# A change to a kernel

A Trainium2 kernel in Tile. Each change is traced through the code before it is run; then its result is given, and at the end why.

## The inputs

From the reference program:

~~~python
D_MODEL = 1024
BATCH = 1
SEQ = 512
DEPTH = 2
CTX_LEN = 256
GRID_W = 64
HEAD_DIM = 64
MIX_DIM = D_MODEL
NORM_EPS = 1e-6
RWKV_HEADS = D_MODEL // 4 // HEAD_DIM
RWKV_DIM = RWKV_HEADS * HEAD_DIM
RWKV_W_LORA = 64
RWKV_A_LORA = 64
RWKV_G_LORA = 128
RWKV_COLS = 3 * RWKV_DIM + 2 * RWKV_W_LORA + 2 * RWKV_A_LORA + RWKV_G_LORA
RWKV_GN_EPS = 64e-5
MLA_HEADS = D_MODEL // 2 // HEAD_DIM
MLA_NOPE = 64
MLA_ROPE = 32
MLA_V = HEAD_DIM
MLA_QK = MLA_NOPE + MLA_ROPE
MLA_Q_RANK = D_MODEL // 2
MLA_KV_RANK = D_MODEL // 4
MLA_DIM = MLA_HEADS * MLA_V
MLA_COLS = MLA_Q_RANK + MLA_KV_RANK + MLA_ROPE
Q_BLOCK = 128
ROPE_BASE = 10000.0
MLSTM_HEADS = D_MODEL // 4 // HEAD_DIM
MLSTM_QK = HEAD_DIM // 2
MLSTM_V = HEAD_DIM
MLSTM_DIM = MLSTM_HEADS * MLSTM_V
MLSTM_CHUNK = 64
GATE_SOFTCAP = 15.0
MLSTM_COLS = 2 * MLSTM_HEADS * MLSTM_QK + 2 * MLSTM_DIM + 4 * MLSTM_HEADS
IN_COLS = RWKV_COLS + MLA_COLS + MLSTM_COLS
FFN_HIDDEN = -(-8 * D_MODEL // (3 * 256)) * 256
~~~

The reference program's inputs, by name, type and shape:

~~~text
x: float32 [1, 512, 1024]
c: float32 [1, 1024]
ctx: float32 [1, 256, 1024]
c_ctx: float32 [1024]
mod_w: float32 [2, 1024, 6144]
mod_b: float32 [2, 6144]
norm1_g: float32 [2, 1024]
norm2_g: float32 [2, 1024]
w_in: float32 [2, 1024, 2736]
w_out: float32 [2, 1024, 1024]
ffn_w_in: float32 [2, 1024, 5632]
ffn_w_out: float32 [2, 2816, 1024]
rwkv_mu: float32 [2, 1152]
rwkv_w0: float32 [2, 2, 256]
rwkv_w2: float32 [2, 2, 64, 256]
rwkv_a0: float32 [2, 2, 256]
rwkv_a2: float32 [2, 2, 64, 256]
rwkv_g2: float32 [2, 128, 256]
rwkv_k_k: float32 [2, 256]
rwkv_k_a: float32 [2, 256]
rwkv_r_k: float32 [2, 4, 64]
rwkv_ln_g: float32 [2, 256]
rwkv_ln_b: float32 [2, 256]
mla_q_norm_g: float32 [2, 512]
mla_w_uq: float32 [2, 512, 768]
mla_kv_norm_g: float32 [2, 256]
mla_w_ukv: float32 [2, 256, 1024]
mla_q_qknorm_g: float32 [2, 96]
mla_k_qknorm_g: float32 [2, 96]
mlstm_conv_w: float32 [2, 3, 256]
mlstm_conv_b: float32 [2, 256]
mlstm_i_b: float32 [2, 2, 4]
mlstm_f_b: float32 [2, 2, 4]
mlstm_norm_g: float32 [2, 256]
~~~

## The kernel

This version passes the check below. Parts that the changes do not touch are left out, as marked.

~~~python
import math
from contextlib import ExitStack
from itertools import chain
import numpy as np
import concourse.bass as bass
import concourse.tile as tile
from concourse import mybir
from concourse._compat import with_exitstack
F32 = mybir.dt.float32
F32R = mybir.dt.float32r
I32 = mybir.dt.int32
AF = mybir.ActivationFunctionType
ALU = mybir.AluOpType
AX = mybir.AxisListType
PSUM = bass.MemoryType.PSUM
LZ = 3
GATES = (13, 13)
REST = ((15, 13, 14, 9, 10, 11, 12, 16, 17, 18, 19, 20, 21, 8), (15, 16, 17, 18, 19, 13, 14, 9, 10, 11, 12, 20, 21, 8),
        (13, 14, 15, 9, 10, 11, 12, 16, 17, 18, 19, 8, 20, 21))
KNOB = ('g0g0', 'a1v0')
AHEAD = 3
QN = 2
EB = 6
POST = (0, 0, 0, 0, 0)
POSTA = (1, 1, 1, 1, 1, 1, 1, 0)
YS = 0
FI = 3
MP = ((0, .4), (-1, 0))
HEN = (1, 0, 0)
PACE = ((-1, 0), (-14.2, 2.9))
DRAM = bass.MemoryType.DRAM
P = 128
D = 1024
KD = D // P
TL, TC = 512, 256
T = TL + TC
NT = T // P
DEPTH = 2
FH = 2816
KF = FH // P
PARTS = (8, 7, 7)
EPS = 1e-6
GN_EPS = 64e-5
CDEC = 0.5 * math.exp(-0.5)
QK_SCALE = 96.0 ** -0.5
MAGIC = float(0x5F3759DF)
N_IN = 22
COLS = {}
# ... lines 49 to 54 left out
N_COL = _n
MOD_PE = [m for k in range(5) for m in (k, KD + k)]
MOD_DVE = [(0, m) for m in range(48) if m not in MOD_PE] + [(1, m) for m in range(48)]
FIRST = (0, 1, 2, 5, 3, 6, 4, 7)
def constants():
    f = np.float32
    c = {}
    i = np.arange(P)
    ident = np.eye(P, dtype=f)
    c["c_id"] = np.stack([ident, ident[::-1]], 1)
    c["c_sel"] = np.concatenate([np.ones((P, 1), f), (i[:, None] // 64 == np.arange(2)).astype(f)], 1)
    s, t = np.arange(64)[:, None], np.arange(64)[None, :]
    masks = np.zeros((2, 2, P, 2, 64), f)
    for d in range(2):
# ... lines 69 to 75 left out
    c["c_maskn"] = np.tile(-0.5 * (s > t), (2, 1)).astype(f)
    lev = [(s // l == t // l) & (s % l < l // 2) & (t % l >= l // 2) for l in (32, 64)]
    c["c_lev"] = np.tile(np.stack(lev, 1), (2, 1, 1)).astype(f)
    c["c_pmk"] = np.stack([(i % 4 == 2 * (i // 32 % 2) + h) for h in range(2)], 1).astype(f)
    c["c_hrow"] = (np.arange(4)[:, None, None] == 2 * np.arange(2)[None, :, None] + i[None, None, :] // 64).astype(f)
    c["c_kb"] = np.stack([np.where(i // 64 == j, -0.5, 1.0) for j in range(2)], 1).astype(f)
    c["c_r64"] = np.tile((np.arange(256) % 64 != 0).astype(f), (P, 1))
    j, q = i[:, None], i[None, :]
    c["c_tri"] = np.stack([(j <= q), (j >= q)], 1).astype(f)
    c["c_qsel"] = (i[:, None] // 32 == np.arange(4)).astype(f)
    inv = np.power(f(10000.0), -np.arange(8, dtype=f) / f(8))
    tok = np.arange(TL)
    ang = np.concatenate([(tok // 64).astype(f)[:, None] * inv, (tok % 64).astype(f)[:, None] * inv], 1)
    cos, sin = np.cos(ang).astype(f), np.sin(ang).astype(f)
    rope = np.concatenate([cos, cos, -sin, sin], 1)
    c["c_rope"] = rope.reshape(4, P, 64).transpose(1, 0, 2).copy()
# ... lines 92 to 96 left out
    def cm(w, width=P):
        *b, K, M = w.shape
        w = w.reshape(*b, K // P, P, M // width, width)
        n = len(b)
        return np.ascontiguousarray(w.transpose(*range(n), n + 2, n + 1, n, n + 3))
    def km(w):
        *b, K, M = w.shape
        n = len(b)
        return np.ascontiguousarray(w.reshape(*b, K // P, P, M).transpose(*range(n), n + 1, n, n + 2))
# ... lines 106 to 117 left out
    def heads(v, axis):
        s = v.shape
        v = v.reshape(*s[:axis], 2, 2, 64, *s[axis + 1:])
        return np.swapaxes(v, axis, axis + 1).reshape(s)
# ... lines 122 to 140 left out
    row = np.concatenate([a["mla_q_qknorm_g"][:, 64:], a["mla_k_qknorm_g"][:, 64:], gb], 1)
# ... lines 142 to 149 left out
def trunk(ctx, tc, I, out, dbg=None):
    nc = tc.nc
    pe, ve, ac, gp, sp = nc.tensor, nc.vector, nc.scalar, nc.gpsimd, nc.sync
    cst = ctx.enter_context(tc.tile_pool(name="cst", bufs=1))
    wp = ctx.enter_context(tc.tile_pool(name="wp", bufs=2))
    hp = ctx.enter_context(tc.tile_pool(name="hp", bufs=8))
    sm = ctx.enter_context(tc.tile_pool(name="sm", bufs=2))
    dr = ctx.enter_context(tc.tile_pool(name="dr", bufs=1, space=DRAM))
    def dump(name, ap):
        if dbg is not None and name in dbg:
            gp.dma_start(out=dbg[name], in_=ap)
    def const(name, pool=None):
        t = (pool or cst).tile(list(I[name].shape), F32, name=name, tag=name, bufs=1)
        sp.dma_start(out=t, in_=I[name])
        return t
    cT = const("cT")
    modb = const("mod_b")
    cols = const("cols")
    idj = const("c_id")
    sel = const("c_sel")
    ident, flip = idj[:, 0], idj[:, 1]
    ones1, hsel = sel[:, 0:1], sel[:, 1:3]
    one128 = cst.tile([P, P], F32, name="one128")
    gp.memset(one128, 1.0)
    def col(l, name, j=0, n=1):
        a = COLS[name][0] + j
        return cols[:, l, a:a + n]
    def rsqrt(dst, src, w, tag):
        t = sm.tile([P, 24], F32, name="nwt" + tag, bufs=1)[:, :w]
        ve.tensor_scalar(dst.bitcast(I32), src.bitcast(I32), -0.5, MAGIC, ALU.mult, ALU.add)
        ve.tensor_tensor(t, dst, dst, ALU.mult)
        ve.tensor_tensor(t, t, src, ALU.mult)
        ve.scalar_tensor_tensor(t, t, -10.0 / 3, t, ALU.add, ALU.mult)
        ve.scalar_tensor_tensor(dst, t, 5.0, dst, ALU.add, ALU.mult)
        ve.tensor_tensor(t, dst, dst, ALU.mult)
        ve.scalar_tensor_tensor(t, t, -0.5 * 9 / 64 * 3 / 8, src, ALU.mult, ALU.mult)
        return ve.scalar_tensor_tensor(dst, t, 1.5 * 3 / 8, dst, ALU.add, ALU.mult)
    def split(hi, lo, src, en=ve):
        ac.activation(hi, src, AF.Copy)
        return en.tensor_tensor(lo, src, hi.bitcast(F32), ALU.subtract)
    def weight(src, k, m, en=ve):
        raw = wp.tile([P, 1024], F32, name="wr", bufs=2)[:, :k * m].rearrange("p (k m) -> p k m", m=m)
        hi = wp.tile([P, 1024], F32R, name="wh", bufs=2)[:, :k * m].rearrange("p (k m) -> p k m", m=m)
        lo = wp.tile([P, 1024], F32R, name="wl", bufs=2)[:, :k * m].rearrange("p (k m) -> p k m", m=m)
        sp.dma_start(out=raw, in_=src)
        split(hi, lo, raw, en)
        return hi, lo
    def pages(n, order=None):
        t = {k: hp.tile([P, 2, T], F32R, name="hpage") for k in order or range(n)}
        return [(t[k][:, 0], t[k][:, 1]) for k in range(n)]
    def mm3(o, a, b, start, stop):
        pe.matmul(o, a[0], b[0], start=start, stop=False)
        pe.matmul(o, a[0], b[1], start=False, stop=False)
        pe.matmul(o, a[1], b[0], start=False, stop=stop)
    KORD = (0, 1, 6, 7, 2, 3, 4, 5)
    def spans(nt):
        return ((0, TL), (TL, nt)) if nt > TL else ((0, nt),)
    def gemm(pool, parts, act, ranges, order=None):
        kl = [(h, lo, j, k0 + j) for h, lo, k0 in parts for j in order or range(h.shape[1])]
        for a, b in ranges:
            ps = pool.tile([P, 512], F32, name="gm")[:, :b - a]
            for i, (h, lo, j, k) in enumerate(kl):
                for n, (x, y) in enumerate(((h, 0), (h, 1), (lo, 0))):
                    pe.matmul(ps, x[:, j], act[k][y][:, a:b], start=(i == 0 and n == 0),
                              stop=(i == len(kl) - 1 and n == 2))
            yield ps, a, b
    def gemm_both(pools, ws, act, order):
        o = [[(f()[:, :b - a], a, b) for f, (a, b) in zip(fs, spans(T))] for fs in pools]
        for i, k in enumerate(order):
            for ps, ((h, lo, _),) in zip(o, ws):
                for n, (x, y) in enumerate(((h, 0), (h, 1), (lo, 0))):
                    for p, a, b in ps:
                        pe.matmul(p, x[:, k], act[k][y][:, a:b], start=(i == 0 and n == 0),
                                  stop=(i == KD - 1 and n == 2))
        return o
    sc = cst.tile([P, KD, 2], F32, name="sc")
# ... lines 226 to 228 left out
    mods = [cst.tile([P, 48, 2], F32, name=f"mod{l}") for l in range(DEPTH)]
    gains = [cst.tile([P, 2, KD, 2], F32, name=f"gain{l}") for l in range(DEPTH)]
    def mod_pe(k, wk, bufs, pool):
        w = wk.tile([P, KD, 2 * P], F32, name="wm", bufs=bufs)
        sp.dma_start(out=w, in_=I["mod_p"][k])
        pt = pool.tile([P, 512], F32, name="mps", bufs=2)
# ... lines 235 to 237 left out
        row = wk.tile([2, 2 * P], F32, name="mrow")
# ... lines 239 to 246 left out
    def silu_rows(wk, pm):
        cb = wk.tile([P, 2, D], F32, name="cB", bufs=1)
        t = wk.tile([P, 2, D], F32, name="cT2", bufs=1)
        for s in range(2):
            for j in range(0, KD, 4):
                ps = pm.tile([P, 512], F32, name="psm")
                for i in range(4):
                    pe.transpose(ps[:, i * P:(i + 1) * P], sc[:, j + i, s:s + 1].to_broadcast([P, P]), ident)
                ac.activation(cb[:, s, j * P:(j + 4) * P], ps, AF.Copy)
        return cb, t
    def mod_dve(l, m, cb, t, wk, bufs):
        w = wk.tile([P, D], F32, name="wd", bufs=bufs)
        md = sp.dma_start(out=w, in_=I["mod_d"][MOD_DVE.index((l, m))])
        for s in ((1, 0) if l == 0 or m < 16 else (0,)):
            ve.tensor_tensor_reduce(out=t[:, s], in0=w, in1=cb[:, s], scale=1.0, scalar=modb[:, l, m:m + 1],
                                    op0=ALU.mult, op1=ALU.add, accum_out=mods[l][:, m, s:s + 1])
        return md
    def gain(l, which, a=0, b=KD):
        n = 1 if l == DEPTH - 1 and which == 1 else 2
        s = mods[l][:, 24 * which + 8 + a:24 * which + 8 + b, :n]
        g = col(l, ("g1", "g2")[which], a, b - a).unsqueeze(2).to_broadcast([P, b - a, n])
        ve.scalar_tensor_tensor(gains[l][:, which, a:b, :n], s, 1.0, g, ALU.add, ALU.mult)
    def norm_stat(acc, X, k, a, b, tmp, en):
        if k == 0:
            ac.activation(acc[:, a:b], X[:, k, a:b], AF.Square)
        else:
            sq = tmp.tile([P, 512], F32, name="sq")[:, :b - a]
            ac.activation(sq, X[:, k, a:b], AF.Square)
            en.tensor_tensor(acc[:, a:b], acc[:, a:b], sq, ALU.add)
    def norm_scale(acc, rng, pm, tag="ss", bufs=1):
        a0 = rng[0][0]
        w = (rng[-1][1] - a0) // P
        ss = pm.tile([P, 512], F32, name=tag, bufs=bufs)
        for n in range(w):
            pe.matmul(ss[:, n:n + 1], acc[:, a0 + n * P:a0 + n * P + P], ones1, start=True, stop=True)
        rs = sm.tile([P, 8], F32, name="rs")[:, :w]
        ms = sm.tile([P, 8], F32, name="ms")[:, :w]
# ... lines 284 to 286 left out
        for a, b in rng:
            bc = pm.tile([P, 512], F32, name="psm")[:, :b - a]
# ... lines 289 to 293 left out
    def norm_page(l, which, X, h, bc, k, a, b, tmp):
        s = int(a >= TL)
        u = tmp.tile([P, 512], F32, name="hu", bufs=3)[:, :b - a]
        ve.tensor_tensor(u, X[:, k, a:b], bc, ALU.mult)
        ac.activation(u, u, AF.Identity, bias=mods[l][:, 24 * which + k, s:s + 1],
                      scale=gains[l][:, which, k, s:s + 1])
        split(h[k][0][:, a:b], h[k][1][:, a:b], u, (ve, gp)[k % 2])
    zs = [dr.tile([N_IN - 8, P, T], F32, name=f"zs{l}") for l in range(DEPTH)]
    ktd = dr.tile([8, 96, T], F32, name="ktd")
    qtd = dr.tile([8, 96, T], F32, name="qtd")
    xs = dr.tile([P, KD, TL], F32, name="xs")
    def in_weight(l, m):
        return [(*weight(I["w_in"][l, m], KD, P), 0)]
    def pads(z):
        for i in (0, 513, 770):
            gp.memset(z[:, i:i + 1], 0.0)
    def shift(t, z, u, c, n):
        e = 769 if n > TL else 512
        ve.tensor_tensor(u[:, :e], z[:, 0:e], z[:, 2:e + 2], ALU.add)
        for a, b in ((0, TL), (TL, n)):
            if b > a:
                o = a + (a > 0)
                i = ve.scalar_tensor_tensor(t[:, a:b], u[:, o:o + b - a], c, t[:, a:b], ALU.mult, ALU.add)
        return i
    ORDER = ((4, 5, 0, 1, 2, 3), (5, 4, 3, 2, 1, 0))
    WK = [(p, j, slice(64 * j, 64 * j + 64), slice(64 - 64 * j, 128 - 64 * j)) for p in range(2) for j in range(2)]
    def joint(a0, a1):
        return bass.AP(tensor=a0.tensor, offset=a0.offset,
                       ap=[list(a0.ap[0]), [a1.offset - a0.offset, 2]] + [list(x) for x in a0.ap[1:]])
    def rwkv_in(l, ctx_out, h, rp, rq, tp, pm, pc, early, each):
        nt = T if ctx_out else TL
        der = rp.tile([P, 24], F32, name="der")
# ... lines 326 to 331 left out
        vt, yt = (rp.tile([P, 2, T], F32, name=n) for n in ("vt", "yt"))
        rr, kx, kk = (rq.tile([P, 2, T], F32, name=n) for n in ("rr", "kx", "kk"))
        wa = [q.tile([P, T], F32, name="wa") for q in (rp, rq)]
        vx = tp.tile([P, 2, T], F32, name="vx", bufs=1)
        dst = [rr[:, 0], rr[:, 1], kx[:, 0], kx[:, 1], vx[:, 0], vx[:, 1], *wa]
        ks, kr = (rp.tile([P, 24], F32, name=n) for n in ("ks", "kr"))
        vt = vt[:, :, :].rearrange("p a (n b) -> p (a n) b", b=256)
        def keys():
            ssk = pm.tile([P, 512], F32, name="psm")[:, :24].rearrange("p (n h) -> p n h", h=4)
            for p in range(2):
                sq = tp.tile([P, T], F32, name="zk")
# ... lines 343 to 347 left out
            krr = tp.tile([P, T], F32, name="zk")[:4]
            for a, b in ((0, 4), (4, 6)):
                pk = pm.tile([P, 512], F32, name="psm")
# ... lines 351 to 353 left out
            for p in range(2):
                for a, b in ((0, 512), (512, T)):
                    bc = pm.tile([P, 512], F32, name="psm")[:, :b - a]
# ... lines 357 to 359 left out
        def values():
            for n in range(NT):
                ps = pm.tile([P, 512], F32, name="psm")
                for p in range(2):
                    pe.transpose(ps[:, p * P:(p + 1) * P], vx[:, p, n * P:(n + 1) * P], ident)
                ac.activation(vt[:, n], ps[:, :256], AF.Copy)
        for m in (2, 3, 4, 5, 6, 7, 0, 1):
            n = nt if m in (0, 1) else T
            z = tp.tile([P, 772], F32, name="zp")
# ... lines 369 to 374 left out
            u = tp.tile([P, 772], F32, name="zu")
# ... lines 376 to 386 left out
        bs = rp.tile([P, NT, 4], F32, name="bs")
        psb = pm.tile([P, 512], F32, name="psm")[:, :24].rearrange("p (n h) -> p n h", h=4)
        for p in range(2):
            rk = tp.tile([P, T], F32, name="zk")
# ... lines 391 to 396 left out
    def rwkv_scan(l, ctx_out, data, wk, rs, pm, pc):
        rr, kx, kk, vt, yt, wa, bs, der = data
        hw = wk.tile([P, 8], F32, name="hw", bufs=1)
        ve.tensor_scalar(hw, cols[:, l, COLS["w0"][0]:COLS["a0"][1]], 0.5, None, ALU.mult)
        lora = wk.tile([P, 2, 256], F32, name="lora", bufs=1)
# ... lines 402 to 404 left out
        S = rs.tile([P, 2, 2, 64], F32, name="st")
        gp.memset(S, 0.0)
        flat = lambda ap: ap.rearrange("p a b -> p (a b)")
        el = lambda: wk.tile([P, 2, 2, P], F32, name="el", bufs=4)
        q64 = lambda n, **k: wk.tile([P, 2, 2, 2, 64], F32, name=n, **k)
        f8 = lambda t: t[:, :, :, :, :].rearrange("p d a c b -> p (d a c) b")
        flat8 = lambda t: t[:, :, :, :, :].rearrange("p d a c b -> p (d a c b)")
        ps512 = lambda: pm.tile([P, 512], F32, name="psm")
        v8 = lambda t: t.rearrange("p (q b) -> p q b", b=64)
        b8 = lambda m: m.unsqueeze(1).to_broadcast([P, 8, 64])
        def prep(nd, has_y):
            tok = [slice(n * P, (n + 1) * P) for n in nd]
            both = lambda t: joint(t[:, :, tok[0]], t[:, :, tok[1]])
            def lowrank(i):
                t = el()
                ps = [ps512()[:, :256].rearrange("p (a t) -> p a t", a=2) for d in range(2)]
                for p in range(2):
                    for d in range(2):
                        hr = slice(64 * d, 64 * d + 64)
                        pe.matmul(ps[d][:, p], lora[hr, i, p * P:(p + 1) * P], wa[i][hr, tok[d]], start=True, stop=True)
                for d in range(2):
                    for p in range(2):
                        c = 4 * i + 2 * d + p
                        ac.activation(t[:, d, p], ps[d][:, p], AF.Tanh, scale=0.5, bias=hw[:, c:c + 1])
                return t
# ... lines 430 to 439 left out
            ex = wk.tile([P, 2, 2, 2, 65], F32, name="ex", bufs=1)
# ... lines 441 to 446 left out
            wl = rs.tile([P, 2, 2, 2], F32, name="wl", bufs=2)
# ... lines 448 to 458 left out
            pr = rs.tile([P, 2, 2, 2, 2, 64], F32, name="pr")
            kb = wk.tile([P, 2, 2, 2, 2, 64], F32, name="kb", bufs=1)
# ... lines 461 to 480 left out
            U = q64("ntr", bufs=1)
            ve.tensor_tensor(f8(U), pnv, b8(maskn), ALU.mult)
            nq = 2 if has_y else 1
            av = wk.tile([P, 2, 2, 2, 2, 64], F32, name="av", bufs=1)
            ar = rs.tile([P, 2, 2, 2, 2, 64], F32, name="ar")
# ... lines 486 to 499 left out
            kt = rs.tile([P, 2, 2, 2, 2, 64], F32, name="kt")
# ... lines 501 to 508 left out
            vu = rs.tile([P, 2, 2, 2, 2, 64], F32, name="vu")
# ... lines 510 to 513 left out
            x1 = rs.tile([P, 2, 2, 2, 64], F32, name="x1", bufs=1)
# ... lines 515 to 521 left out
            tb = lambda: wk.tile([P, 16, 2, 16], F32, name="tb", bufs=1)
# ... lines 523 to 526 left out
            N = wk.tile([P, 16, 16], F32, name="nb", bufs=1)
            X = wk.tile([P, 16, 16], F32, name="xb", bufs=1)
# ... lines 529 to 534 left out
            tm = wk.tile([P, 512], F32, name="iz", bufs=1)
# ... lines 536 to 541 left out
            W = wk.tile([P, 8, 8], F32, name="wb", bufs=1)
# ... lines 543 to 548 left out
            MT, M = q64("imt"), q64("im")
# ... lines 550 to 554 left out
            def each(x, y):
                o = pm.tile([P, 512], F32, name="inv")
                for q, (d, p, c) in enumerate(dpc):
                    a, b = (x, y) if not isinstance(x, tuple) else (x[d], y[d])
                    for j in range(2):
                        hr = slice(64 * j, 64 * j + 64)
                        i = pe.matmul(v8(o)[hr, q], a[hr, d, p, c], b[hr, d, p, c], start=True, stop=True)
                marks.append(i)
                return o
            pz = each(U, M)
            Z = q64("iz", bufs=1)
# ... lines 566 to 571 left out
            Z = q64("iz", bufs=1)
            ve.tensor_tensor(f8(Z), v8(pz), b8(lev[:, 1]), ALU.mult)
            p1 = each((MT2, Z), (Z, MT2))
            mf = rs.tile([P, 2, 2, 2, 64], F32, name="mf", bufs=1)
# ... lines 576 to 579 left out
        def scan(nd, has_y, pr, ar, kt, vu, x1, mf, wl):
# ... lines 581 to 584 left out
            for e in range(2):
                cd = (e, 1 - e)
                pA = pc.tile([P, 2, 2, 2, 64], F32, name="pA")
                pB = pc.tile([P, 2, 2, 2, 64], F32, name="pB")
                for d, p, j, hr in dpj:
                    pe.matmul(pA[hr, 0, d, p], pr[hr, d, p, cd[d], 0], S[hr, d, p], start=True, stop=True)
                xsb = rs.tile([P, 2, 2, 64], F32, name="xsb", bufs=1)
# ... lines 592 to 600 left out
                S2 = rs.tile([P, 2, 2, 64], F32, name="st")
# ... lines 602 to 615 left out
                S = S2
# ... lines 617 to 621 left out
    def rwkv_post(l, ctx_out, data, y, wk, psum):
        rr, kx, kk, vt, yt, wa, bs, der = data
        nn = (T if ctx_out else TL) // P
        g2 = wk.tile([P, 256], F32, name="g2", bufs=1)
        sp.dma_start(out=g2, in_=I["g2"][l])
        n_ = nn * P
        z = wk.tile([P, 772], F32, name="gz", bufs=1)
# ... lines 629 to 636 left out
        u = wk.tile([P, 772], F32, name="gu", bufs=1)
# ... lines 638 to 641 left out
        half = lambda: wk.tile([P, 256], F32, name="ph", bufs=3)
        st = wk.tile([P, 3, NT, 4], F32, name="pst", bufs=1)
# ... lines 644 to 679 left out
    LAT_ONLY = (8, 9, 10, 11, 12, 16, 20, 21)
    def in_rest(l, ctx_out, h, krt, wk, pool, marks):
        for at, m in enumerate(REST[int(KNOB[l][3])]):
            if at == GATES[l]:
                yield
            i = int(PACE[l][0] + PACE[l][1] * at)
            with behind(marks[i:i + 1] if i >= 0 else ()):
                in_tile(l, ctx_out, h, krt, wk, pool, m)
    def in_tile(l, ctx_out, h, krt, wk, pool, m):
        if True:
            n = TL if (not ctx_out and m in LAT_ONLY) else T
            for ps, a, b in gemm(pool, in_weight(l, m), h, spans(n)):
                z = wk.tile([P, 512], F32, name="ze", bufs=2)[:, :b - a]
# ... lines 693 to 696 left out
                pt = pool.tile([P, 512], F32, name="gm")[:, :(b - a) // P * 48].rearrange("p (n c) -> p n c", c=48)
# ... lines 698 to 700 left out
    def page(wk, l, m, n, tag, **kw):
        t = wk.tile([P, 772], F32, name=tag, **kw)[:, :n]
        sp.dma_start(out=t, in_=zs[l][m - 8, :, :n])
        return t
    def latent(l, tiles, gname, n, wk, pool):
        ss = pool.tile([P, 512], F32, name="gm")[:, :8]
# ... lines 707 to 722 left out
        ms = sm.tile([P, 8], F32, name="ms")[:, :nn]
        rs = sm.tile([P, 8], F32, name="r" + gname, bufs=1)[:, :nn]
# ... lines 725 to 727 left out
    def mla_up(l, ctx_out, lat, wk, pm, krt, post, marks):
        steps = iter(POST)
        def fill():
            for _ in range(next(steps, 0)):
                next(post, None)
# ... lines 733 to 735 left out
        rows = wk.tile([P, 64], F32, name="rows", bufs=1)
        sp.dma_start(out=rows, in_=I["rows"][:, l, 0:64])
        units = 0
        def up(act, wt, n, M):
            nonlocal units
            ps = pm.tile([P, 512], F32, name="up")[:, :M]
            i = int(MP[l][0] + units * MP[l][1])
            units += 1
            for k in range(len(act)):
              with behind(marks[i:i + 1] if i >= 0 else ()):
                mm3(ps, [x[:, n * P:(n + 1) * P] for x in act[k]], wt[k], k == 0, k == len(act) - 1)
            return ps
        def up_weight(name, K, a, b):
            wt = []
            for k in range(0, K, 2):
                hi, lo = weight(I[name][l, :, k:k + 2, a:b], 2, b - a)
                wt += [(hi[:, i], lo[:, i]) for i in range(2)]
            return wt
        rt = wk.tile([P, 2, 4, 64], F32, name="rt", bufs=1)
# ... lines 755 to 760 left out
        def rotate(t, i, n0, n1, H):
            m = min(n1, 4) - n0
            if m > 0:
                v, f = t[:, :m], rt[:, i, n0:n0 + m]
                b = wk.tile([P, 4, 4, 32], F32, name="rb", bufs=1)[:, :m, :H]
# ... lines 766 to 775 left out
        def by_channel(src, H, dst, n, h0):
            for a in range(0, H, 4):
                ps = pm.tile([P, 512], F32, name="bc")
                for h in range(4):
                    pe.transpose(ps[:96, h * P:(h + 1) * P], src[:, a + h], ident)
                t = wk.tile([96, 4, P], F32, name="stg", bufs=3)
                ac.activation(t, ps[:96, :512].rearrange("p (h b) -> p h b", b=P), AF.Copy)
                sp.dma_start(out=dst[h0 + a:h0 + a + 4, :, n * P:(n + 1) * P].rearrange("h c t -> c h t"), in_=t)
        def heads(act, r, wt, n0, n1, H, w, extra, dst, h0):
            t = wk.tile([P, 2, 8, 96], F32, name="kn")
            t = t[:, :, :, :].rearrange("p n h c -> p (n h) c")[:, :(n1 - n0) * H]
            t = t.rearrange("p (n h) c -> p n h c", h=H)
            st = wk.tile([P, 2, 24], F32, name="qst")[:, :, :(n1 - n0) * H]
            for n in range(n0, n1):
# ... lines 790 to 792 left out
                sq = wk.tile([P, 512], F32, name="ksq")[:, :H * w].rearrange("p (h b) -> p h b", b=w)
# ... lines 794 to 814 left out
        kr2 = wk.tile([P, NT, 1, 32], F32, name="kr2", bufs=1)
        ks = wk.tile([P, NT], F32, name="ks1", bufs=1)
        sq = wk.tile([P, 512], F32, name="ksq")[:, :NT * 32].rearrange("p (n c) -> p n c", c=32)
# ... lines 818 to 832 left out
        vs = [hp.tile([P, 2, 8, 96], F32, name="hpage") for _ in range(3)]
        for v in vs:
            gp.memset(v[:, :, :, 64:96], 1.0)
        V = [vs[n // 2][:, n % 2] for n in range(NT)]
# ... lines 837 to 841 left out
    def mla_attend(l, ctx_out, y, V, wk, wk2, pm, pv, post):
        nq = T if ctx_out else TL
        psum = lambda: pm.tile([P, 512], F32, name="mx")
        qkg = const("qkg", wk)
        gain = wk.tile([96, 1], F32, name="qkgain", bufs=1)
        ve.tensor_tensor(gain, qkg[:96, l, 0:1], qkg[:96, l, 1:2], ALU.mult)
        idr = wk.tile([P, P], F32R, name="idr", bufs=1)
        ac.activation(idr, ident, AF.Copy)
        def load(h):
            r = []
            for src, i, n in ((ktd, 1, T), (qtd, 0, nq)):
                t = wk.tile([96, T], F32, name="kq", bufs=2)[:, :n]
                dma = sp.dma_start(out=t, in_=src[h, :, :n])
                hi, lo = (w.tile([97, T], F32R, name=f"k{i}{j}", bufs=2)[:, :n] for j, w in enumerate((wk, wk2)))
# ... lines 856 to 865 left out
        def maxima(kq, q0, q1, k0):
            kh, kl, qh, ql = kq
            w = q1 - q0
            mr = wk.tile([P, 4], F32R, name="mr")
            for n in range(q0, q1):
                ps = pm.tile([P, 1024], F32, name="mx", bufs=1)
# ... lines 872 to 877 left out
            pt = pm.tile([P, 512], F32, name="pt")
# ... lines 879 to 882 left out
        def attend(h, kq, q0, q1, k0):
            kh, kl, qh, ql = kq
            w, qs = (q1 - q0) * P, slice(q0 * P, q1 * P)
            po = pv.tile([P, 512], F32, name="po")
            hr = slice(64 * (h % 2), 64 * (h % 2) + 64)
            v0 = 96 * h - 64 * (h % 2)
            kts = range(k0 // P, NT)
            for kt in kts:
                ks = slice(kt * P, (kt + 1) * P)
                ps = pv.tile([P, 512], F32, name="st")[:, :w]
                pe.matmul(ps, kh[0:97, ks], qh[0:97, qs], start=True, stop=False)
                pe.matmul(ps, kh[0:96, ks], ql[0:96, qs], start=False, stop=False)
                pe.matmul(ps, kl[0:96, ks], qh[0:96, qs], start=False, stop=True)
                e = wk2.tile([P, 512], F32, name="pe", bufs=EB)[:, :w]
                ac.activation(e, ps, AF.Exp, scale=QK_SCALE)
# ... lines 898 to 901 left out
            row = wk2.tile([P, 512], F32, name="row")[o:o + 1, :w]
            ac.activation(row, po[o:o + 1, :w], AF.Copy)
            pd = pm.tile([P, 512], F32, name="pt")
            for n in range(q1 - q0):
                pe.transpose(pd[:, n:n + 1], row[:, n * P:(n + 1) * P], one128[o:o + 1, 0:1])
            r = wk.tile([P, 4], F32, name="rden")
            ve.reciprocal(r[:, :q1 - q0], pd[:, :q1 - q0])
            bc = pm.tile([P, 512], F32, name="pt")
# ... lines 910 to 917 left out
        for _ in maxima(kq, *ranges[0]):
# ... lines 919 to 935 left out
        for _ in post:
            pass
        return loads, done
    def gates(l, krt, Q, wk, pool):
        psum = lambda: pool.tile([P, 512], F32, name="gm")
        room = [wk.tile([P, 772], F32, name="lz", bufs=LZ) for _ in range(2)]
        used = [0, 0]
        def small(i, *s):
            n = math.prod(s)
            t = room[i][:, used[i]:used[i] + n]
            used[i] += n
            if len(s) == 1:
                return t
            names = "abcd"[:len(s)]
            return t.rearrange(f"p ({' '.join(names)}) -> p {' '.join(names)}", **dict(zip(names, s)))
        gb = wk.tile([P, 16], F32, name="gb", bufs=1)
        sp.dma_start(out=gb, in_=I["rows"][:, l, 64:80])
        cap = small(0, NT, 16)
        ve.tensor_tensor(cap, krt[:, :, 32:48], gb.unsqueeze(1).to_broadcast([P, NT, 16]), ALU.add)
        ac.activation(cap, cap, AF.Tanh, scale=1.0 / 15)
        c5 = cap.rearrange("p n (d g h) -> p n g d h", d=2, g=2)
        G = small(0, NT, 2, 8)
# ... lines 958 to 964 left out
        pf = psum()[:, :NT * 8].rearrange("p (n g h) -> p n g h", g=2, h=4)
        pe.matmul(pf, flip, G[:, :, :, 4:8], start=True, stop=True)
        st = small(1, 2, NT, 8)
        for g in range(2):
# ... lines 969 to 974 left out
        R = NT * 8
# ... lines 976 to 981 left out
        pr = psum()
        for i, t in enumerate((b, ml)):
            pe.matmul(pr[0:1, R * i:R * i + R], t[:, P - 1:P], ident[0:R, 0:R], start=True, stop=True)
        row = sm.tile([1, 3 * R], F32, name="grow", bufs=1)
        ve.tensor_copy(row[:, 0:2 * R], pr[0:1, 0:2 * R])
        ve.memset(row[:, 2 * R:2 * R + 8], 0.0)
        for k in range(NT - 1):
            o = row[:, 2 * R + 8 * k + 8:2 * R + 8 * k + 16]
            ve.tensor_tensor(o, row[:, 2 * R + 8 * k:2 * R + 8 * k + 8], row[:, 8 * k:8 * k + 8], ALU.add)
            ve.tensor_tensor(o, o, row[:, R + 8 * k:R + 8 * k + 8], ALU.max)
        pe.matmul(pr[:R, 256:257], row[:, 2 * R:3 * R], one128[0:1, 0:1], start=True, stop=True)
        mi = sm.tile([P, 1], F32, name="gmi", bufs=1)[:R]
        ve.tensor_copy(mi, pr[:R, 256:257])
# ... lines 995 to 1000 left out
        pt = psum()
        for i, t in enumerate((g, e, si, we, m)):
            pe.transpose(pt[:, R * i:R * i + R], t, ident[0:R, 0:R])
        ve.tensor_copy(Q, pt[:, :5 * R].rearrange("p (q n h) -> p q n h", q=5, h=8))
        Qc = small(1, 5, NT, 4)
        gp.tensor_copy(Qc, Q[:, :, :, 4:8])
        pf = psum()[:, :120].rearrange("p (q n h) -> p q n h", q=5, h=4)
        pe.matmul(pf, flip, Qc, start=True, stop=True)
        ve.tensor_copy(Q[:, :, :, 4:8], pf)
        ac.activation(Q[:, 2:4], Q[:, 2:4], AF.Exp)
        ac.activation(Q[:, 4], Q[:, 4], AF.Exp, scale=-1.0)
    def conv(l, nt, wk):
        qk = hp.tile([P, 2, T], F32, name="hpage")
        for j in range(2):
            n = nt if j == 0 else T
            z = wk.tile([P, 772], F32, name="lz", bufs=LZ)
# ... lines 1017 to 1032 left out
    def mlstm(l, ctx_out, y, qk, wk, pm, Q, rp):
        nt = T if ctx_out else TL
        ng = wk.tile([P, 2], F32, name="ng", bufs=1)
        ve.tensor_scalar(ng, col(l, "mn", 0, 2), 0.5, None, ALU.mult)
        so = []
        for j in range(2):
            z = page(wk, l, 20 + j, nt, "mo")
            ac.activation(z[:, :nt], z[:, :nt], AF.Tanh, scale=0.5)
            ve.tensor_scalar(z[:, :nt], z[:, :nt], 1.0, ng[:, j:j + 1], ALU.add, ALU.mult)
            so.append(z)
        tri, qsel = const("c_tri", wk), const("c_qsel", wk)
        q, k = qk[:, 0], qk[:, 1]
        kt = wk.tile([P, NT, P], F32, name="mkt", bufs=1)
        va = wk.tile([P, NT, 4, 65], F32, name="mva", bufs=1)
        gp.memset(va[:, :, :, 64:65], 1.0)
        room = wk.tile([P, 2, T], F32, name="mz", bufs=1)
        vz = [room[:, j] for j in range(2)]
        for j in range(2):
            sp.dma_start(out=vz[j], in_=zs[l][10 + j])
        for n in range(NT):
            ps = pm.tile([P, 512], F32, name=("pss", "pbg")[n % 2])
# ... lines 1054 to 1056 left out
            ac.activation(kt[:, n], ps[:, 0:P], AF.Copy)
            ac.activation(va[:, n, :, 0:64], ps[:, P:3 * P].rearrange("p (h b) -> p h b", b=64), AF.Copy)
        room = wk.tile([P, 3, 512], F32, name="mz", bufs=1)
        more, qz = (rp.tile([P, 512], F32, name="ze", bufs=2) for _ in range(2))
        rooms = [room[:, j] for j in range(3)] + [more]
        later = {}
        hs = hp.tile([P, NT, 256], F32, name="hpage")
        seen = set()
        C = []
        for d in range(2):
            c = wk.tile([P, 4, 65], F32, name=f"C{d}", bufs=1)
# ... lines 1068 to 1070 left out
        def chunk(d, i, n):
            has_y = ctx_out or n < 4
            tok = slice(n * P, (n + 1) * P)
            c4 = slice(4 * d, 4 * d + 4)
            pbc = pm.tile([P, 512], F32, name="pbc")
            pb = pbc[:, :P]
            sb = wk.tile([P, 4, 32], F32, name="sb", bufs=1)
            gp.tensor_copy(sb, Q[:, 2, i, c4].unsqueeze(2).to_broadcast([P, 4, 32]))
            pe.transpose(pb, sb[:, :, :].rearrange("p h b -> p (h b)"), ident)
            end = P - 1 if d == 0 else 0
            so = wk.tile([P, 1], F32, name="so")
            ve.tensor_copy(so, pb[:, end:end + 1])
            if has_y:
                qd = wk.tile([P, P], F32, name="qd")
                ve.tensor_tensor(qd, q[:, tok], pb, ALU.mult)
                pbg = pm.tile([P, 512], F32, name="pbg")
                for h in range(4):
# ... lines 1088 to 1091 left out
                else:
                    pss = pm.tile([P, 512], F32, name="pss")
                    gp.tensor_tensor(qz.rearrange("p (h t) -> p h t", t=P), q[:, tok].unsqueeze(1).to_broadcast([P, 4, P]),
                                     qsel[:, :].unsqueeze(2).to_broadcast([P, 4, P]), ALU.mult)
                    pe.matmul(pss, k[:, tok], qz, start=True, stop=True)
                    later[n] = rooms.pop()
                    s = wk.tile([P, 4, P], F32, name="m4", bufs=3)[:, :, :].rearrange("p h t -> p (h t)")
                    for o, e in ((s, d), (later[n], 1 - d)):
                        ve.tensor_tensor(o.rearrange("p (h t) -> p h t", t=P), pss.rearrange("p (h t) -> p h t", t=P),
                                         tri[:, e].unsqueeze(1).to_broadcast([P, 4, P]), ALU.mult)
                s = s.rearrange("p (h t) -> p h t", t=P)
                x = wk.tile([P, 4, P], F32, name="m4", bufs=3)
# ... lines 1104 to 1108 left out
                pn = pm.tile([P, 512], F32, name="pn")[:, :260].rearrange("p (h b) -> p h b", b=65)
                pe.matmul(pn.rearrange("p h b -> p (h b)"), qd, C[d][:, :, :].rearrange("p h b -> p (h b)"),
                          start=True, stop=False)
                for h in range(4):
                    pe.matmul(pn[:, h], x[:, h], va[:, n, h], start=False, stop=(h == 3))
                r = wk.tile([P, 4, 1], F32, name="mr")
                ve.scalar_tensor_tensor(r, pn[:, :, 64:65], -1.0, Q[:, 4, i, c4].unsqueeze(2), ALU.mult, ALU.max)
                ve.tensor_tensor(r, r, pn[:, :, 64:65], ALU.max)
                ve.reciprocal(r, r)
                hv = hs[:, n].rearrange("p (h b) -> p h b", b=64)
                rb = r.to_broadcast([P, 4, 64])
                if n in seen:
                    t = wk.tile([P, 4, 64], F32, name="m1")
                    ve.tensor_tensor(t, pn[:, :, 0:64], rb, ALU.mult)
                    gp.tensor_tensor(hv, hv, t, ALU.add)
                else:
                    seen.add(n)
                    ve.tensor_tensor(hv, pn[:, :, 0:64], rb, ALU.mult)
            if i == NT - 1:
                return
            kd = wk.tile([P, 4, 32], F32, name="kd4", bufs=1)
            gp.tensor_tensor(kd, kt[:, n].rearrange("p (h b) -> p h b", b=32),
                             Q[:, 3, i, c4].unsqueeze(2).to_broadcast([P, 4, 32]), ALU.mult)
            pc = pbc[:, P:P + 260].rearrange("p (h b) -> p h b", b=65)
            mm = pe.matmul(pc.rearrange("p h b -> p (h b)"), kd[:, :, :].rearrange("p h b -> p (h b)"),
                      va[:, n].rearrange("p h b -> p (h b)"), start=True, stop=True)
            cl = wk.tile([P, 4, 65], F32, name="cl", bufs=1)
            ve.tensor_tensor(cl, pc, qsel[:, :].unsqueeze(2).to_broadcast([P, 4, 65]), ALU.mult)
            ve.scalar_tensor_tensor(C[d], C[d], so, cl, ALU.mult, ALU.add)
            marks.append(mm)
        def finish(ns):
            st = wk.tile([P, 2, 8], F32, name="mst")
            for i, n in enumerate(ns):
                sq = wk.tile([P, 256], F32, name="m1")
                ac.activation(sq, hs[:, n], AF.Square)
                ve.tensor_reduce(st[:, 0, 4 * i:4 * i + 4], sq[:, :].rearrange("p (h b) -> p h b", b=64), AX.X, ALU.add)
            ve.tensor_scalar(st[:, 0], st[:, 0], 1.0 / 64, EPS, ALU.mult, ALU.add)
            rsqrt(st[:, 1], st[:, 0], 8, "m")
            for i, n in enumerate(ns):
                hv = hs[:, n].rearrange("p (h b) -> p h b", b=64)
                ve.tensor_tensor(hv, hv, st[:, 1, 4 * i:4 * i + 4].unsqueeze(2).to_broadcast([P, 4, 64]), ALU.mult)
                ps = pm.tile([P, 512], F32, name="pss")
                for j in range(2):
                    pe.transpose(ps[:, j * P:(j + 1) * P], hs[:, n, j * P:(j + 1) * P], ident)
                tok = slice(n * P, (n + 1) * P)
                for j in range(2):
                    ve.tensor_tensor(y[:, 6 + j, tok], ps[:, j * P:(j + 1) * P], so[j][:, tok], ALU.mult)
        for i in range(NT):
            for d in range(2):
# ... lines 1158 to 1162 left out
    def residual(l, which, X, m, ps, a, b):
        s = int(a >= TL)
        return ve.scalar_tensor_tensor(X[:, m, a:b], ps, mods[l][:, 24 * which + 16 + m, s:s + 1], X[:, m, a:b],
                                       ALU.mult, ALU.add)
    def xload(X, l):
        for k in range(KD):
            if l == 0:
                sp.dma_start(out=X[:, k], in_=I["xT"][:, k])
            else:
                sp.dma_start(out=X[:, k, :TL], in_=xs[:, k])
    def pool(name, bufs=2, side="left", space=None):
        kw = {"space": space} if space is not None else {"side": side}
        return tc.tile_pool(name=name, bufs=bufs, reuse_waits="tile", **kw)
    def behind(marks):
        st = ExitStack()
        for i in marks:
            st.enter_context(tc.issue_after(i.ins))
        return st
    early = ExitStack()
    xm = early.enter_context(pool("xm"))
    with pool("x0") as xp, pool("p0", 2, space=PSUM) as pm:
        X = xp.tile([P, KD, T], F32, name="X", bufs=1)
        acc = xp.tile([P, T], F32, name="acc", bufs=1)
# ... lines 1186 to 1192 left out
        for at in range(KD + AHEAD):
            if at < KD:
# ... lines 1195 to 1200 left out
                else:
                    mm = mod_pe(k, xp, 4, pm)
            if at == 1:
                w23 = [in_weight(0, m) for m in (2, 3)]
            if at >= AHEAD:
                k = FIRST[at - AHEAD]
                for bc, a, b in bcs:
                    norm_page(0, 0, X, h, bc, k, a, b, xp)
    kbs = const("c_kb")
    r64 = const("c_r64")
    mask = const("c_mask")
    maskn = const("c_maskn")
    lev = const("c_lev")
    pmk = const("c_pmk")
    marks = (md, mm)
    todo = [(0, m) for m in range(16, 48)] + [(1, m) for m in range(48)]
    def mod_some(n, wk, bufs, ins):
        with tc.issue_after(ins.ins):
            for _ in range(min(n, len(todo))):
                mod_dve(*todo.pop(0), cb, t, wk, bufs)
    for l in range(DEPTH):
        ctx_out = l < DEPTH - 1
        nt = T if ctx_out else TL
        krt = sm.tile([P, NT, 48], F32, name="krt", bufs=1)
        Q = sm.tile([P, 5, NT, 8], F32, name="Q", bufs=1)
        rstack, mstack = ExitStack(), ExitStack()
        rp = rstack.enter_context(pool(f"rp{l}", 1, "right"))
        with pool(f"pm{l}", 2, space=PSUM) as pm, pool(f"pc{l}", 1, space=PSUM) as pc, \
                pool(f"pt{l}", 2, space=PSUM) as pgm, pool(f"rq{l}", 1, "right") as rq:
            both = {}
            if l == 0:
                gm = lambda: pgm.tile([P, 512], F32, name="gm")
                pab = [lambda n=n: pc.tile([P, 2, 2, 2, 64], F32, name=n)[:, :, :, :, :].rearrange(
                    "p a b c d -> p (a b c d)") for n in ("pA", "pB")]
                both = dict(zip((2, 3), gemm_both(((gm, gm), pab), w23, h, FIRST)))
            with pool(f"tp{l}") as tp, behind(marks if l == 0 else ()):
                data = rwkv_in(l, ctx_out, h, rp, rq, tp, pm, pgm, both, lambda i: mod_some(2 if l == 0 else 0, xm, 4, i))
            early.close()
            with pool(f"rs{l}") as rs, pool(f"rg{l}") as wk:
                marks = rwkv_scan(l, ctx_out, data, wk, rs, pm, pc)
                for _ in in_rest(l, ctx_out, h, krt, rp, pgm, marks):
                    gates(l, krt, Q, rs, pgm)
                qk = conv(l, nt, rs)
                lat = [latent(l, (13, 14), "kvn", T, rs, pgm), latent(l, (9, 10, 11, 12), "qn", nt, rs, pgm)]
        y = mstack.enter_context(pool(f"y{l}", 1)).tile([P, KD, T], F32, name="y")
# ... lines 1246 to 1248 left out
        with pool(f"pb{l}", 1, space=PSUM) as psb, pool(f"pu{l}", 2, space=PSUM) as pm, \
                pool(f"mu{l}") as wk:
            marks = mlstm(l, ctx_out, y, qk, wm, psb, Q, rp)
            psum = [lambda: pm.tile([P, 512], F32, name="bc")]
            post = rwkv_post(l, ctx_out, data, y, wp2, psum)
            V = mla_up(l, ctx_out, lat, wk, pm, krt, post, marks)
        lstack.close()
        with pool(f"ma{l}") as wk, pool(f"mb{l}") as wk2, pool(f"pv{l}", 2, space=PSUM) as pv, pool(f"pa{l}", 2, space=PSUM) as pm:
            psum[0] = lambda: pm.tile([P, 512], F32, name="pt")
# ... lines 1258 to 1260 left out
        with ExitStack() as st:
            xp = st.enter_context(pool(f"x{l + 1}", 1, "right"))
            X = xp.tile([P, KD, T], F32, name="X")
# ... lines 1264 to 1276 left out
            def add(which, get, act, order, each, after=None):
                if after is not None:
                    rng = spans(nt) if nt > TL else ((0, 256), (256, 512))
                    acc = tmp.tile([P, T], F32, name="acc", bufs=1)
# ... lines 1281 to 1311 left out
            for part, size in enumerate(PARTS):
                hid = []
                for j in range(k0, k0 + size):
                    wg = [(*weight(I["ffn_in"][l, j, 0], KD, P), 0)]
                    wu = [(*weight(I["ffn_in"][l, j, 1], KD, P), 0)]
                    hh = fp.tile([P, 2, T], F32R, name="hid", bufs=PARTS[0])
                    for (pgt, a, b), (pup, _, _) in zip(gemm(pgm, wg, h, spans(nt)), gemm(pgm, wu, h, spans(nt))):
                        t2 = fp.tile([P, 512], F32, name="ft")[:, :b - a]
# ... lines 1320 to 1325 left out
                def done(m, ins):
                    if l == DEPTH - 1 and part == len(PARTS) - 1:
                        sp.dma_start(out=out[:, m], in_=X[:, m, :TL])
                    elif part < 2:
                        mod_some(1, tmp, 3, ins)
# ... lines 1331 to 1341 left out
def kernel(**inputs):
# ... lines 1343 to 1346 left out
    ins = {n: nc.dram_tensor(f"in_{n}", a.shape, mybir.dt.from_np(a.dtype), kind="ExternalInput").ap()
           for n, a in arrays.items()}
    out = nc.dram_tensor("out_0", (P, KD, TL), F32, kind="ExternalOutput").ap()
# ... lines 1350 to 1355 left out
~~~

## The check

Each version is built for the chip and then run in the instruction-level simulator with its race detector on. The run must end, and the outputs must be finite and agree with the reference within bounds. A version can fail by a data race, a semaphore race, a deadlock, NaN or inf, wrong values, a read of memory that it has not written, or a refusal by the build. The simulator fills memory that was never written with NaN and refuses most reads of bytes that still belong to an earlier tile. Tile gives a tile its slot at its first write; tiles of one tag take their slots in the order in which the code first writes them, while other ready work may be reordered; a deadlock over slots is found when the kernel is built. The race detector takes semaphore waits and drains, with what follows from them, as order. Queue order serves between TensorE's matmuls and transposes, except in the row-tile case below; on another engine it does not order a compute instruction's write after an earlier compute instruction's read, whatever the distance. It also counts as data races, when nothing orders them, two engines on one PSUM bank and 32-partition quadrant, reads included; two matmuls from different row tiles of one tiling mode into one bank and quadrant; and two Pool instructions in which different Q7 cores both read or both write the same 16 partitions, the cores being counted from each operand's start partition. A wait on an engine's compute instruction covers its earlier compute instructions. Most reads of SBUF or PSUM bytes last written under another tensor's name are refused, padding included.

## Change 1, to the kernel above

~~~diff
--- before.py
+++ after.py
@@ -82,7 +82,6 @@
     c["c_r64"] = np.tile((np.arange(256) % 64 != 0).astype(f), (P, 1))
     j, q = i[:, None], i[None, :]
     c["c_tri"] = np.stack([(j <= q), (j >= q)], 1).astype(f)
-    c["c_qsel"] = (i[:, None] // 32 == np.arange(4)).astype(f)
     inv = np.power(f(10000.0), -np.arange(8, dtype=f) / f(8))
     tok = np.arange(TL)
     ang = np.concatenate([(tok // 64).astype(f)[:, None] * inv, (tok % 64).astype(f)[:, None] * inv], 1)
@@ -1040,7 +1039,8 @@
             ac.activation(z[:, :nt], z[:, :nt], AF.Tanh, scale=0.5)
             ve.tensor_scalar(z[:, :nt], z[:, :nt], 1.0, ng[:, j:j + 1], ALU.add, ALU.mult)
             so.append(z)
-        tri, qsel = const("c_tri", wk), const("c_qsel", wk)
+        tri = const("c_tri", wk)
+        HR = [slice(32 * h, 32 * h + 32) for h in range(4)]
         q, k = qk[:, 0], qk[:, 1]
         kt = wk.tile([P, NT, P], F32, name="mkt", bufs=1)
         va = wk.tile([P, NT, 4, 65], F32, name="mva", bufs=1)
@@ -1057,14 +1057,14 @@
             ac.activation(kt[:, n], ps[:, 0:P], AF.Copy)
             ac.activation(va[:, n, :, 0:64], ps[:, P:3 * P].rearrange("p (h b) -> p h b", b=64), AF.Copy)
         room = wk.tile([P, 3, 512], F32, name="mz", bufs=1)
-        more, qz = (rp.tile([P, 512], F32, name="ze", bufs=2) for _ in range(2))
+        more = rp.tile([P, 512], F32, name="ze", bufs=2)
         rooms = [room[:, j] for j in range(3)] + [more]
         later = {}
         hs = hp.tile([P, NT, 256], F32, name="hpage")
         seen = set()
         C = []
         for d in range(2):
-            c = wk.tile([P, 4, 65], F32, name=f"C{d}", bufs=1)
+            c = wk.tile([P, 65], F32, name=f"C{d}", bufs=1)
             gp.memset(c, 0.0)
             C.append(c)
         marks = []
@@ -1091,9 +1091,8 @@
                     rooms.append(s)
                 else:
                     pss = pm.tile([P, 512], F32, name="pss")
-                    gp.tensor_tensor(qz.rearrange("p (h t) -> p h t", t=P), q[:, tok].unsqueeze(1).to_broadcast([P, 4, P]),
-                                     qsel[:, :].unsqueeze(2).to_broadcast([P, 4, P]), ALU.mult)
-                    pe.matmul(pss, k[:, tok], qz, start=True, stop=True)
+                    for h, hr in enumerate(HR):
+                        pe.matmul(pss[:, h * P:(h + 1) * P], k[hr, tok], q[hr, tok], start=True, stop=True)
                     later[n] = rooms.pop()
                     s = wk.tile([P, 4, P], F32, name="m4", bufs=3)[:, :, :].rearrange("p h t -> p (h t)")
                     for o, e in ((s, d), (later[n], 1 - d)):
@@ -1107,8 +1106,8 @@
                 ac.activation(x, x, AF.Exp, scale=-1.0)
                 ve.tensor_tensor(x, x, s, ALU.mult)
                 pn = pm.tile([P, 512], F32, name="pn")[:, :260].rearrange("p (h b) -> p h b", b=65)
-                pe.matmul(pn.rearrange("p h b -> p (h b)"), qd, C[d][:, :, :].rearrange("p h b -> p (h b)"),
-                          start=True, stop=False)
+                for h, hr in enumerate(HR):
+                    pe.matmul(pn[:, h], qd[hr], C[d][hr], start=(h == 0), stop=False)
                 for h in range(4):
                     pe.matmul(pn[:, h], x[:, h], va[:, n, h], start=False, stop=(h == 3))
                 r = wk.tile([P, 4, 1], F32, name="mr")
@@ -1129,12 +1128,10 @@
             kd = wk.tile([P, 4, 32], F32, name="kd4", bufs=1)
             gp.tensor_tensor(kd, kt[:, n].rearrange("p (h b) -> p h b", b=32),
                              Q[:, 3, i, c4].unsqueeze(2).to_broadcast([P, 4, 32]), ALU.mult)
-            pc = pbc[:, P:P + 260].rearrange("p (h b) -> p h b", b=65)
-            mm = pe.matmul(pc.rearrange("p h b -> p (h b)"), kd[:, :, :].rearrange("p h b -> p (h b)"),
-                      va[:, n].rearrange("p h b -> p (h b)"), start=True, stop=True)
-            cl = wk.tile([P, 4, 65], F32, name="cl", bufs=1)
-            ve.tensor_tensor(cl, pc, qsel[:, :].unsqueeze(2).to_broadcast([P, 4, 65]), ALU.mult)
-            ve.scalar_tensor_tensor(C[d], C[d], so, cl, ALU.mult, ALU.add)
+            pc = pbc[:, P:P + 65]
+            for h, hr in enumerate(HR):
+                mm = pe.matmul(pc[hr], kd[:, h], va[:, n, h], start=True, stop=True)
+            ve.scalar_tensor_tensor(C[d], C[d], so, pc, ALU.mult, ALU.add)
             marks.append(mm)
         def finish(ns):
             st = wk.tile([P, 2, 8], F32, name="mst")
~~~

### Trace

1. The diff, hunk by hunk.
- Hunk 1 drops the host constant `c_qsel`.
- Hunk 2 drops the `qsel` load and defines `HR`, four slices 0:32, 32:64, 64:96, 96:128.
- Hunk 3 drops `qz` (tag `ze`, pool `rp`, bufs 2), keeps `more`, and shrinks `C0`, `C1` from [128, 4, 65] to [128, 65].
- Hunk 4 removes the GpSimd write of `qz` and replaces one K=128 matmul into `pss` by four K=32 matmuls, operands at partitions `hr`, outputs at columns `h * P`.
- Hunk 5 replaces one matmul into `pn` by four K=32 matmuls `qd[hr]`, `C[d][hr]` into `pn[:, h]`, `start` on h = 0 only.
- Hunk 6 shrinks `pc` to `pbc[:, 128:193]`, writes it by four matmuls into `pc[hr]`, drops `cl`, and updates `C[d]` straight from PSUM.

2. Names. Is `qsel` or `qz` still used? The printed uses were the `qz` product, the `pss` matmul that read `qz` and the `cl` product, and all go. Parts of `chunk`, `mlstm` and `kernel` are left out and are not guessed at. In the printed lines no stale name remains.

3. Tag `ze`. Before, `more` and `qz` held both slots after `in_tile` had finished with the tag. Now only `more` holds one. Fewer live tiles of the tag cannot add a slot cycle. `more` is written by `ve.tensor_tensor(o.rearrange(...), pss..., tri[:, e]...)` after `later[n] = rooms.pop()`, as before; the first pop returns `more`.

4. `C[d]`. `gp.memset(c, 0.0)` writes all 128 × 65 values before any read. In the old layout `cl` was `pc` masked by `qsel`, so partition p held non-zero data only in block p // 32. The new layout keeps just that block: `C[d][hr]` is head h's [32, 65] state. The scalar `so` is [128, 1], one value per partition, head p // 32, and fits the new shape. The content is equal to the old non-zero part.

5. The `pss` matmuls, which trips reach them. `has_y = ctx_out or n < 4`; for l = 0 `ctx_out` is True, so every chunk has y. `later` starts empty, and the `else` branch is the one that fills `later[n]`, so the first visit to a tile n takes it. The condition itself is in left-out lines, but the other branch can only draw on what this one stored.

6. The loop by hand. `pss = pm.tile([P, 512], F32, name="pss")` is 512 × 4 = 2048 bytes per partition, exactly one bank.
- h = 0: `k[0:32, tok]`, `q[0:32, tok]`, output `pss[:, 0:128]`, bytes 0 to 511, partitions 0 to 127.
- h = 1: operands at 32:64, output columns 128:256, bytes 512 to 1023.
- h = 2: operands at 64:96, columns 256:384.
- h = 3: operands at 96:128, columns 384:512.
Each has K = 32, M = 128, N = 128, so all four use one tiling mode, and each writes all four quadrants of the same bank.

7. Legality of these operands. The Trainium skill, TensorE: Matmul & The Clock Gate, states that the row position follows the start partition of the SBUF operands at 0, 32, 64 or 96, and that K = 32 slices at those starts run concurrently. Stationary and moving operands start on the same partition in each trip, and the output starts at 0. The starts 0, 32, 64, 96 are all in that list, so the operands are legal and fall in row tiles 0, 1, 2, 3.

8. Is anything ordering h = 0 against h = 1? Their inputs `q` and `k` come from `qk`, written in `conv` long before; whatever wait is needed is taken before the first of them. Between the four there is no instruction of another engine to wait on and no drain. The column ranges are disjoint, so no data dependency joins them. Tile gives two TensorE instructions queue order only, and the check says queue order does not serve across row tiles. The Trainium skill, PSUM — Partial Sum Buffer, states that different row tiles may not access one bank at the same time, that software must synchronise them, and that a different address in the same bank and quadrant still collides. The h = 0 and h = 1 matmuls are two row tiles of one mode writing one bank and quadrant: the check counts this as a data race, on every schedule.

9. Comparison with the existing split in `lowrank`. There `hr = slice(64 * d, ...)` selects row tiles, and `ps = [ps512()... for d in range(2)]` gives each row tile its own PSUM tile. In `each`, `v8(o)[hr, q]` sends each row tile to its own partitions, hence other quadrants. The new `pss` loop has neither separation.

10. The `pn` matmuls. `pn` is 260 fp32 columns of one bank. Trip h reads `qd[hr]` ([32, 128]) and `C[d][hr]` ([32, 65]) and writes columns 65h to 65h + 64 on partitions 0 to 127: 0:65, 65:130, 130:195, 195:260. Again four row tiles of one mode write one bank in all quadrants, back to back, with no wait among them. This is a second race of the same kind, later in the same chunk.

11. The flags on `pn`, taken as if ordered. h = 0 has `start=True` and clears the bits of the bank on four quadrants; h = 1 to 3 find clear bits and overwrite; the loop `pe.matmul(pn[:, h], x[:, h], va[:, n, h], start=False, ...)` then adds. The sums would be right, and only through h = 0 landing first, which step 10 leaves unordered.

12. The `pc` matmuls. `kd[:, h]` is [128, 32], `va[:, n, h]` is [128, 65], output `pc[hr]` at PSUM partitions 32h to 32h + 31, columns 128:193. K = 128 from partition 0, so these are column tiles of one row position, each in its own quadrant; starts 0 to 96 are legal. Each `start=True` clears only its quadrant's bits, and nothing accumulates. `pb` occupies columns 0:128 of the same tile; its VectorE readers are serialised against these matmuls by Tile's same-bank tracking. All 128 partitions are written before `ve.scalar_tensor_tensor(C[d], C[d], so, pc, ...)`, which has a single PSUM tensor input. Tile also orders this write of `C[d]` after the `pn` matmuls that read it. No fault here.

13. Removed waits. The old `pss` matmul waited on GpSimd for `qz`; that guarded only `qz`. `mm` is still defined, as the last of four, for `marks.append(mm)`. SBUF use shrinks and the PSUM tags are unchanged.

14. Weighing. The arithmetic is equivalent and the printed operands are legal, so the build should go through. The first fault met is in the first chunk of layer 0's `mlstm`: the four row-tile matmuls into the single bank of `pss`, with the `pn` loop repeating it. Both are certain, not schedule-dependent. The forecast is a data race reported as a PSUM bank conflict between row tiles.

Verdict before the run: it fails with a data race (chance of passing: 4 in 100).

### Result

The version failed with a data race.

~~~text
PsumBankConflict: PSUM bank conflict (core 0): PE WRITE(pn_4533) and the earlier PE WRITE(pn_4533) both use PSUM bank 3, partitions 0-31, and nothing orders them: the earlier instruction is PE instruction #2505 and engine PE is only synchronized with PE instructions through #2498. PSUM collision: two Tensor Engine matmuls from different row tiles (stationary operands at SBUF partitions 0 and 32, tiling mode 32x128) write the same PSUM bank quadrant (partitions 0-127 and 0-127) without ordering. The PE array runs different row tiles of one tiling mode concurrently; on trn2 this is NRT error 1004 (PSUM_COLLISION) at 4 or more fp32 columns per matmul and silently wrong sums at 1-2 columns.
Prior Instruction I-4534 :  PE Matmult wait:S[DVE_49]>=563 out=[dt.float32@pn_4533_set:[[512, 128], [1, 65]]] in=[dt.float32@C0_4501_set:[[65, 32], [1, 65]], dt.float32@qd_4511_set:[[128, 32], [1, 128]]] start_tensor_calc=True stop_tensor_calc=False tile_size=(32, 128) tile_position=(0, 0) 
Current Instruction I-4535 :  PE Matmult out=[dt.float32@pn_4533_set+65:[[512, 128], [1, 65]]] in=[dt.float32@C0_4501_set+2080:[[65, 32], [1, 65]], dt.float32@qd_4511_set+4096:[[128, 32], [1, 128]]] start_tensor_calc=False stop_tensor_calc=False tile_size=(32, 128) tile_position=(32, 0) 
~~~

## Trying a fix

Steps 10 and 8 found this fault. The two writes of `pn_4533` in bank 3, at tile positions (0, 0) and (32, 0), are step 10's trips h = 0 and h = 1; step 8 names the same slip on `pss`. The repair takes both loops off row tiles.

~~~diff
--- before.py
+++ after.py
@@ -1058,5 +1058,8 @@
             ac.activation(va[:, n, :, 0:64], ps[:, P:3 * P].rearrange("p (h b) -> p h b", b=64), AF.Copy)
         room = wk.tile([P, 3, 512], F32, name="mz", bufs=1)
-        more = rp.tile([P, 512], F32, name="ze", bufs=2)
+        more, qz = (rp.tile([P, 512], F32, name="ze", bufs=2) for _ in range(2))
+        qd = wk.tile([P, 4, P], F32, name="qd", bufs=1)
+        gp.memset(qz, 0.0)
+        gp.memset(qd, 0.0)
         rooms = [room[:, j] for j in range(3)] + [more]
         later = {}
@@ -1082,6 +1085,6 @@
             ve.tensor_copy(so, pb[:, end:end + 1])
             if has_y:
-                qd = wk.tile([P, P], F32, name="qd")
-                ve.tensor_tensor(qd, q[:, tok], pb, ALU.mult)
+                for h, hr in enumerate(HR):
+                    ve.tensor_tensor(qd[hr, h], q[hr, tok], pb[hr], ALU.mult)
                 pbg = pm.tile([P, 512], F32, name="pbg")
                 for h in range(4):
@@ -1093,5 +1096,6 @@
                     pss = pm.tile([P, 512], F32, name="pss")
                     for h, hr in enumerate(HR):
-                        pe.matmul(pss[:, h * P:(h + 1) * P], k[hr, tok], q[hr, tok], start=True, stop=True)
+                        ve.tensor_copy(qz[hr, h * P:(h + 1) * P], q[hr, tok])
+                    pe.matmul(pss, k[:, tok], qz, start=True, stop=True)
                     later[n] = rooms.pop()
                     s = wk.tile([P, 4, P], F32, name="m4", bufs=3)[:, :, :].rearrange("p h t -> p (h t)")
@@ -1107,6 +1111,6 @@
                 ve.tensor_tensor(x, x, s, ALU.mult)
                 pn = pm.tile([P, 512], F32, name="pn")[:, :260].rearrange("p (h b) -> p h b", b=65)
-                for h, hr in enumerate(HR):
-                    pe.matmul(pn[:, h], qd[hr], C[d][hr], start=(h == 0), stop=False)
+                for h in range(4):
+                    pe.matmul(pn[:, h], qd[:, h], C[d], start=(h == 0), stop=False)
                 for h in range(4):
                     pe.matmul(pn[:, h], x[:, h], va[:, n, h], start=False, stop=(h == 3))
~~~

All `pss` and `pn` matmuls now have K = 128 from partition 0, so queue order serves. Zeros outside the diagonal blocks of `qz` and `qd` replace the mask, and VectorE fills the blocks, which avoids Q7 core overlaps. `qz` retakes its old `ze` slot; `qd` takes 2048 bytes, below what compact `C` and the missing `cl` free. Remaining risks are a use of `qd` in left-out lines and the order of the `pn` start; both look small. Chance of passing: 86 in 100.

The patched version passed the check.

The passing run confirms the cure: no row tiles remain in the `pss` and `pn` loops, and nothing was switched off. The two loops were mended together, so neither hunk is proven alone; the patched version was not run on a chip. Given up are the K = 32 matmuls and the removal of `qz`. `qd` now has one buffer, so the next chunk's fill waits for the `pn` matmuls that read it. Compact `C[d]` and the `pc` loop stay.

## Why change 1 failed

The deciding rule stands in the message and in the Trainium skill, PSUM — Partial Sum Buffer: different row tiles of one tiling mode may not write one bank and quadrant at once, even at disjoint columns, and software must order them. Each matmul in the message writes 65 columns, above the threshold for error 1004, so a chip is harmed too if they overlap. Before the change, one K = 128 matmul from partition 0 wrote all of `pss`, and one made the first write of `pn`, so there were no row tiles to order.

The trace in hindsight. Steps 8 and 10 decided it; step 10 names the loop that the message reports. Step 14 is false in "The first fault met is in the first chunk of layer 0's `mlstm`: the four row-tile matmuls into the single bank of `pss`": the first conflict reported is in the `pn` loop. It took code order for run order, though Tile may reorder ready work; likely the `pn` loop was issued earlier. Step 8's race on `pss` follows from the same rule but was not run on its own. Step 5 rested on a left-out condition, step 2 on printed lines only. The patched version keeps the compact `C[d]` of step 4 and the `pc` loop of step 12 and passed, which bears both steps out. The failing run had already shown for step 7 that the build accepts the operands.

To carry over. When matmuls of one tiling mode fall in different row tiles, as K = 32 matmuls with operands starting at partitions 0, 32, 64 and 96 do, check that no two of them from different row tiles write the same PSUM bank and quadrant with only queue order between them; disjoint columns of one tile do not separate them. Where several such loops exist, code order does not tell which is met first.
